# A change to a kernel

A Trainium2 kernel in Tile. Each change is traced through the code before it is run; then its result is given, and at the end why.

## The reference

~~~python
import math
import jax, jax.numpy as jnp
from jax import lax
import numpy as np
D_MODEL = 1024
BATCH = 1
SEQ = 2048
DEPTH = 1
MEM_LEN = 256
ATT_WIDTH = D_MODEL // 2
HEAD_DIM = 64
N_ATT_HEADS = ATT_WIDTH // HEAD_DIM
CONV_WIDTH = D_MODEL - ATT_WIDTH
CONV_K = 3
DILATED_PATTERNS = ((128, 1), (512, 4), (2048, 16))
N_MEM_HEADS = 4
MEM_HEAD_DIM = D_MODEL // N_MEM_HEADS
D_FF = 4 * D_MODEL
NORM_EPS = 1e-6
NEG_INF = -1e30
IN_COLS = 3 * ATT_WIDTH + 3 * CONV_WIDTH
kernel_name = "hybrid_dilated_attn_shortconv_block"
def rms_norm(x, g):
    xf = x.astype(jnp.float32)
    y = xf * lax.rsqrt(jnp.mean(xf * xf, axis=-1, keepdims=True) + NORM_EPS)
    return (y * g.astype(jnp.float32)).astype(x.dtype)
def dilated_window_attention(q, k, v, window, dilation):
    b, s, h, e = q.shape
    steps = window // dilation
    span = steps * dilation
    s_pad = -(-s // span) * span
    nb = s_pad // span
    pad = ((0, 0), (0, s_pad - s), (0, 0), (0, 0))
    def blocks(t):
        return jnp.pad(t, pad).reshape(b, nb, steps, dilation, h, e)
    def with_prev(t):
        prev = jnp.pad(t, ((0, 0), (1, 0), (0, 0), (0, 0), (0, 0), (0, 0)))[:, :-1]
        return jnp.concatenate([prev, t], axis=2)
    qb = blocks(q)
    kk = with_prev(blocks(k))
    vv = with_prev(blocks(v))
    scale = 1.0 / math.sqrt(e)
    scores = jnp.einsum('bnqrhe,bnkrhe->bnrhqk', qb, kk).astype(jnp.float32) * scale
    i = jnp.arange(steps)[:, None]
    j = jnp.arange(2 * steps)[None, :]
    band = (j >= i) & (j <= i + steps)
    has_prev = (jnp.arange(nb) > 0)[:, None, None]
    valid = band[None] & (has_prev | (j[None] >= steps))
    scores = jnp.where(valid[None, :, None, None], scores, NEG_INF)
    lse = jax.nn.logsumexp(scores, axis=-1)
    p = jnp.exp(scores - lse[..., None]).astype(v.dtype)
    o = jnp.einsum('bnrhqk,bnkrhe->bnqrhe', p, vv)
    o = o.reshape(b, s_pad, h, e)[:, :s]
    lse = jnp.transpose(lse, (0, 1, 4, 2, 3)).reshape(b, s_pad, h)[:, :s]
    return o, lse
def short_gated_conv(bg, cg, xc, conv_w):
    u = cg * xc
    up = jnp.pad(u, ((0, 0), (CONV_K - 1, 0), (0, 0)))
    s = u.shape[1]
    conv = sum(up[:, tap:tap + s] * conv_w[tap] for tap in range(CONV_K))
    return bg * conv
def hybrid_mixer(h, w_in, conv_w, g_attn_out, g_conv_out, w_out):
    b, s, _ = h.shape
    proj = h @ w_in
    q, k, v, bg, cg, xc = jnp.split(proj, 6, axis=-1)
    q = q.reshape(b, s, N_ATT_HEADS, HEAD_DIM)
    k = k.reshape(b, s, N_ATT_HEADS, HEAD_DIM)
    v = v.reshape(b, s, N_ATT_HEADS, HEAD_DIM)
    outs, lses = [], []
    for window, dilation in DILATED_PATTERNS:
        o, lse = dilated_window_attention(q, k, v, window, dilation)
        outs.append(o)
        lses.append(lse)
    mix_w = jax.nn.softmax(jnp.stack(lses, axis=0), axis=0)
    attn = jnp.einsum('pbsh,pbshe->bshe', mix_w, jnp.stack(outs, axis=0).astype(jnp.float32))
    attn = attn.astype(h.dtype).reshape(b, s, ATT_WIDTH)
    conv = short_gated_conv(bg, cg, xc, conv_w)
    merged = jnp.concatenate([rms_norm(attn, g_attn_out), rms_norm(conv, g_conv_out)], axis=-1)
    return merged @ w_out
def memory_cross_attention(h, mem_n, w_q_mem, w_kv_mem, w_o_mem):
    b, s, _ = h.shape
    q = (h @ w_q_mem).reshape(b, s, N_MEM_HEADS, MEM_HEAD_DIM)
    kv = mem_n @ w_kv_mem
    k, v = jnp.split(kv, 2, axis=-1)
    k = k.reshape(b, MEM_LEN, N_MEM_HEADS, MEM_HEAD_DIM)
    v = v.reshape(b, MEM_LEN, N_MEM_HEADS, MEM_HEAD_DIM)
    scores = jnp.einsum('bshe,bmhe->bhsm', q, k).astype(jnp.float32) / math.sqrt(MEM_HEAD_DIM)
    p = jax.nn.softmax(scores, axis=-1).astype(v.dtype)
    o = jnp.einsum('bhsm,bmhe->bshe', p, v).reshape(b, s, D_MODEL)
    return o @ w_o_mem
def squared_relu_mlp(h, w_up, w_down):
    a = jax.nn.relu(h @ w_up)
    return (a * a) @ w_down
def setup_inputs(seed: int = 0) -> dict:
    key = jax.random.key(seed)
    ks = jax.random.split(key, 17)
    f32 = jnp.float32
    def dense(k, fan_in, shape, gain=1.0):
        return jax.random.normal(k, shape, f32) * (gain * fan_in ** -0.5)
    def gain(k, n):
        return 1.0 + 0.02 * jax.random.normal(k, (n,), f32)
    return {
        "x": jax.random.normal(ks[0], (BATCH, SEQ, D_MODEL), f32),
        "mem": jax.random.normal(ks[1], (BATCH, MEM_LEN, D_MODEL), f32),
        "g_mix": gain(ks[2], D_MODEL),
        "w_in": dense(ks[3], D_MODEL, (D_MODEL, IN_COLS)),
        "conv_w": dense(ks[4], CONV_K, (CONV_K, CONV_WIDTH)),
        "g_attn_out": gain(ks[5], ATT_WIDTH),
        "g_conv_out": gain(ks[6], CONV_WIDTH),
        "w_out": dense(ks[7], D_MODEL, (D_MODEL, D_MODEL), 0.5),
        "g_xattn": gain(ks[8], D_MODEL),
        "g_mem": gain(ks[9], D_MODEL),
        "w_q_mem": dense(ks[10], D_MODEL, (D_MODEL, D_MODEL)),
        "w_kv_mem": dense(ks[11], D_MODEL, (D_MODEL, 2 * D_MODEL)),
        "w_o_mem": dense(ks[12], D_MODEL, (D_MODEL, D_MODEL), 0.5),
        "g_mlp": gain(ks[13], D_MODEL),
        "w_up": dense(ks[14], D_MODEL, (D_MODEL, D_FF)),
        "w_down": dense(ks[15], D_FF, (D_FF, D_MODEL), 0.5),
        "g_final": gain(ks[16], D_MODEL),
    }
def reference(x, mem, g_mix, w_in, conv_w, g_attn_out, g_conv_out, w_out,
              g_xattn, g_mem, w_q_mem, w_kv_mem, w_o_mem,
              g_mlp, w_up, w_down, g_final):
    for _ in range(DEPTH):
        x = x + hybrid_mixer(rms_norm(x, g_mix), w_in, conv_w, g_attn_out, g_conv_out, w_out)
        x = x + memory_cross_attention(rms_norm(x, g_xattn), rms_norm(mem, g_mem),
                                       w_q_mem, w_kv_mem, w_o_mem)
        x = x + squared_relu_mlp(rms_norm(x, g_mlp), w_up, w_down)
    return rms_norm(x, g_final)
_drawn_inputs = setup_inputs
def setup_inputs(seed=0):
    import zlib
    import numpy as np
    out = dict(_drawn_inputs(seed))
    spreads = {}
    factors = {'g_mix': 3.424,
     'g_attn_out': 8.0,
     'g_conv_out': 8.0,
     'g_xattn': 8.0,
     'g_mem': 8.0,
     'g_mlp': 4.941,
     'g_final': 2.866}
    for name, (base, spread) in spreads.items():
        noise = np.random.default_rng([zlib.crc32(name.encode()), seed]).standard_normal(out[name].shape)
        drawn = base * np.exp(spread * noise) if base else spread * noise
        out[name] = __import__('jax').numpy.asarray(drawn.astype(out[name].dtype))
    for name, factor in factors.items():
        out[name] = (out[name] * factor).astype(out[name].dtype)
    return out
~~~

## The kernel

This version passes the check below. Parts that the changes do not touch are left out, as marked.

~~~python
import concourse.bass as bass
from concourse import mybir
F32 = mybir.dt.float32
F32R = mybir.dt.float32r
AF = mybir.ActivationFunctionType
OP = mybir.AluOpType
AX = mybir.AxisListType
PSUM = bass.MemoryType.PSUM
T, D, FF, J = 2048, 1024, 4096, 256
KC = D // 128
NTB = T // 512
HT = 1024
EPS = 1e-6
NEG = -1e30
QIX = {(pat, l): 2 * pat + l for pat in range(3) for l in range(2)}
NPAGE, NW, NS = 20, 6, 9
def f(ap):
    return ap.bitcast(F32)
class Later:
    def __init__(self):
        self.t, self.n, self.todo = 0, 0, []
    def at(self, d, fn, *args):
        self.todo.append((self.t + d, self.n, fn, args))
        self.n += 1
    def tick(self):
        self.t += 1
        due = sorted(x for x in self.todo if x[0] <= self.t)
        self.todo = [x for x in self.todo if x[0] > self.t]
        for _, _, fn, args in due:
            fn(*args)
    def flush(self):
        while self.todo:
            self.tick()
def body(tc, a, out):
    with tc.manual_schedule():
        _body(tc, a, out)
def _body(tc, a, out):
    nc = tc.nc
    pe, dve, act, pool, sp = nc.tensor, nc.vector, nc.scalar, nc.gpsimd, nc.sync
    cp = tc.alloc_tile_pool(name="const", bufs=1)
    dp = tc.alloc_tile_pool(name="dram", bufs=1, space=bass.MemoryType.DRAM)
    mp = tc.alloc_tile_pool(name="main", bufs=1)
    pp = tc.alloc_tile_pool(name="psum", bufs=1, space=PSUM)
    lt = Later()
    later, tick = lt.at, lt.tick
    def page(shape, dt=F32):
        return mp.tile(shape, dt, name="pg", tag="pg", bufs=NPAGE)
    def w4(shape, dt=F32):
        return mp.tile(shape, dt, name="w4", tag="w4", bufs=NW)
    def s2(shape, dt=F32):
        return mp.tile(shape, dt, name="s2", tag="s2", bufs=NS)
    def bank(shape=(128, 512)):
        return pp.tile(list(shape), F32, name="ps", tag="ps", bufs=8)
    def const(name, shape):
        t = cp.tile(shape, F32, name=name)
        sp.dma_start(t, a[name])
        return t
    vd = dp.tile([3, T, 512], F32, name="vd")
    qkd = dp.tile([4, 8, 128, T], F32, name="qkd")
    cvd = dp.tile([4, 128, T], F32, name="cvd")
    atd = dp.tile([4, 128, T], F32, name="atd")
    x1d = dp.tile([KC, 128, T], F32, name="x1d")
    x2d = dp.tile([KC, 128, T], F32, name="x2d")
    kvd = dp.tile([2, 2, 128, KC, J], F32, name="kvd")
    mzd = dp.tile([4, 2, 3, 2, T], F32, name="mzd")
    btd = dp.tile([4, 3, 2, T], F32, name="btd")
    def split(hi, lo, src, eng=None):
        act.activation(hi, src, AF.Copy)
        (eng or dve).tensor_tensor(lo, src, f(hi), OP.subtract)
    def mm3(ps, items):
        n = len(items)
        for i, (wh, wl, xh, xl) in enumerate(items):
            pe.matmul(ps, wh, xh, start=i == 0, stop=False)
            pe.matmul(ps, wh, xl, start=False, stop=False)
            pe.matmul(ps, wl, xh, start=False, stop=i == n - 1)
    def rsqrt(dst, src, n, width):
        tmp = cp.tile([128, 32], F32, name="tmp", bufs=2)
        ms, s, r, t = (tmp[:, i * n:(i + 1) * n] for i in range(4))
        dve.tensor_scalar(ms, src, 1.0 / width, EPS, OP.mult, OP.add)
        act.activation(s, ms, AF.Sqrt)
        dve.reciprocal(r, s)
        dve.tensor_tensor(t, r, r, OP.mult)
        dve.tensor_tensor(t, t, ms, OP.mult)
        dve.tensor_scalar(t, t, -0.5, 1.5, OP.mult, OP.add)
        dve.tensor_tensor(dst, r, t, OP.mult)
    def rows(acc):
        st = bank()
        n = acc.shape[1] // 128
        for j in range(n):
            pe.matmul(st[:, j:j + 1], acc[:, j * 128:j * 128 + 128], ones, start=True, stop=True)
        return st[:, :n]
    def bcast(r):
        rb = bank()
        n = r.shape[1]
        for j in range(n):
            pe.transpose(rb[:, j * 128:j * 128 + 128], r[:, j:j + 1].to_broadcast([128, 128]), ident)
        return rb[:, :n * 128]
    def rvec():
        return cp.tile([128, 8], F32, name="rvec", bufs=4)
    def addsq(acc, c, eng=None):
        if acc is None:
            acc = s2([128, c.shape[1]])
            act.activation(acc, c, AF.Square)
            return acc
        sq = s2([128, c.shape[1]])
        act.activation(sq, c, AF.Square)
        (eng or pool).tensor_tensor(acc, acc, sq, OP.add)
        return acc
    class Weights:
        def __init__(self, srcs, eng, pair=False, deep=False):
            self.srcs, self.eng, self.pair, self.deep, self.raw, self.hl = srcs, eng, pair, deep, {}, {}
        def load(self, i):
            if i >= len(self.srcs) or i in self.raw:
                return
            if self.pair:
                i -= i % 2
                t = page([128, 2, KC, 128])
                for j in range(2):
                    self.raw[i + j] = t[:, j]
                    sp.dma_start(t[:, j], self.srcs[i + j].rearrange("p (k c) -> p k c", k=KC))
            else:
                self.raw[i] = w4([128, KC, 128])
                sp.dma_start(self.raw[i], self.srcs[i].rearrange("p (k c) -> p k c", k=KC))
        def split(self, i):
            if i < len(self.srcs) and i not in self.hl:
                self.load(i)
                self.hl[i] = w4([128, KC, 128], F32R), w4([128, KC, 128], F32R)
                split(*self.hl[i], self.raw[i], self.eng)
        def get(self, i):
            self.split(i)
            self.load(i + 1)
            self.split(i + 1)
            self.load(i + 2)
            self.load(i + 3)
            if self.pair:
                self.load(i + 4)
            if self.deep:
                self.split(i + 2)
            return self.hl[i]
    xt = {}
    def ld_x(n, pieces=2):
        if n < 8 and n not in xt:
            if n < 2:
                t_ = page([128, KC, 256])
                xt[n] = [t_[:, :4], t_[:, 4:]]
            else:
                xt[n] = [w4([128, 4, 256]) for _ in range(2)]
            if n:
                for i in range(2):
                    sp.dma_start(xt[n][i], a["xT"][:, 4 * i:4 * i + 4, n * 256:n * 256 + 256])
    ld_x(0)
    wvr = [page([128, 4, 512]) for i in range(2)]
    g_mix = cp.tile([128, KC], F32, name="g_mix")
# ... lines 154 to 159 left out
    ones = cp.tile([128, 1], F32, name="ones")
    dve.memset(ones, 1.0)
    dummy = cp.tile([128, 1], F32, name="dummy")
# ... lines 163 to 174 left out
    r1 = cp.tile([128, 16], F32, name="r1")
    r1s = cp.tile([128, 16], F32, name="r1s")
    ss2 = cp.tile([128, 16], F32, name="ss2")
    rc = cp.tile([128, 16], F32, name="rc")
    wv = [[page([128, 4, 512], F32R) for l in range(2)] for i in range(2)]
    H = {}
    rx, rbx, accx = {}, {}, {}
    def xk(n, k):
        return xt[n][k // 4][:, k % 4]
    def stat_sq(n, i):
        if n < 8:
            sq = s2([128, 2, 256])
            act.activation(sq, xt[n][i // 2][:, 2 * (i % 2):2 * (i % 2) + 2], AF.Square)
            accx[n, i] = sq
    def stat_add(n, i):
        if n < 8:
            if i < 3:
                dve.tensor_tensor(accx[n, 0], accx[n, 0], accx[n, i + 1], OP.add)
            else:
                accx[n] = accx[n, 0][:, 0]
                dve.tensor_tensor(accx[n], accx[n], accx[n, 0][:, 1], OP.add)
    def stat_sum(n):
        for i in range(4):
            stat_sq(n, i)
            if i:
                stat_add(n, i - 1)
        stat_add(n, 3)
    def stat_mm(n):
        if n < 8:
            st = rows(accx[n])
            rx[n] = cp.tile([128, 2], F32, name="rx", bufs=4)
            rsqrt(rx[n], st, 2, D)
    def stat_rb(n):
        if n < 8:
            rbx[n] = bcast(rx[n])
    def hslice(k, t0, n, l):
        return H[t0 // 512, k // 4, l][:, k % 4, t0 % 512:t0 % 512 + n]
    def scale_k(n, k):
        if n < 8:
            t0 = n * 256
            for l in range(2):
                if (t0 // 512, k // 4, l) not in H:
                    H[t0 // 512, k // 4, l] = page([128, 4, 512], F32R)
            dve.scalar_tensor_tensor(xk(n, k), xk(n, k), g_mix[:, k:k + 1], rbx[n], op0=OP.mult, op1=OP.mult)
    def split_k(n, k):
        if n < 8:
            split(hslice(k, n * 256, 256, 0), hslice(k, n * 256, 256, 1), xk(n, k), pool)
    def norm_all(n, k0=0, k1=KC):
        for k in range(k0, k1):
            scale_k(n, k)
            split_k(n, k)
    def store_v(b, vs):
        a_, rr = divmod(b, 4)
        sp.dma_start(vd[2, b * 128:b * 128 + 128, :], vs)
        sp.dma_start(vd[1].rearrange("(n rr a u) c -> rr a n u c", n=4, rr=4, a=4)[rr, a_], vs)
        sp.dma_start(vd[0].rearrange("(n r u) c -> r n u c", n=16, r=16)[b], vs)
    def v_block(b, fn=None, *args):
        ps = bank()
        for k in range(KC):
            xh, xl = (hslice(k, b * 128, 128, l) for l in range(2))
            wh, wl = (wv[k // 4][l][:, k % 4] for l in range(2))
            for j, (st_, mv) in enumerate(((xh, wh), (xh, wl), (xl, wh))):
                pe.matmul(ps, st_, mv, start=k == 0 and j == 0, stop=k == KC - 1 and j == 2)
            if fn and k == 3:
                fn(*args)
        return ps
    def v_out(b, ps, scale=1.0):
        vs = s2([128, 512])
        act.activation(vs, ps, AF.Copy, scale=scale)
        later(1, store_v, b, vs)
    def v_outs(n, pss):
        for j in range(2):
            v_out(2 * n + j, pss[j], rx[n][:, j:j + 1])
    XU = {}
    def raw_split(n, k):
        if k == 0:
            XU[n] = [page([128, KC, 256], F32R) for l in range(2)]
        hi, lo = (XU[n][l][:, k] for l in range(2))
        g = g_mix[:, k:k + 1]
        act.activation(hi, xk(n, k), AF.Copy, scale=g)
        dve.scalar_tensor_tensor(lo, xk(n, k), g, f(hi), op0=OP.mult, op1=OP.subtract)
    def raw_v(n, k, pss):
        wh, wl = (wv[k // 4][l][:, k % 4] for l in range(2))
        for j in range(2):
            xh, xl = (XU[n][l][:, k, j * 128:j * 128 + 128] for l in range(2))
            for i, (st_, mv) in enumerate(((xh, wh), (xh, wl), (xl, wh))):
                pe.matmul(pss[j], st_, mv, start=k == 0 and i == 0, stop=k == KC - 1 and i == 2)
    WS = Weights([a["w_in"][i] for i in range(20)], pool)
    pss = [bank(), bank()], [bank(), bank()]
# ... lines 264 to 289 left out
    ps = v_block(4, stat_mm, 3)
# ... lines 291 to 295 left out
    ps = v_block(5, stat_mm, 4)
# ... lines 297 to 312 left out
        ps = v_block(2 * n)
# ... lines 314 to 316 left out
        ps = v_block(2 * n + 1, stat_mm, n + 2)
# ... lines 318 to 335 left out
    def proj(m):
        w = WS.get(m)
        for tb in range(NTB):
            ps = bank()
            mm3(ps, [(w[0][:, k], w[1][:, k], hslice(k, tb * 512, 512, 0), hslice(k, tb * 512, 512, 1))
                     for k in range(KC)])
            yield tb, slice(tb * 512, tb * 512 + 512), ps
            tick()
    def dma(dst, src):
        sp.dma_start(dst, src)
    mem = {}
    def mem_load():
        mem["x"] = page([128, KC, J])
        sp.dma_start(mem["x"], a["memT"])
    def mk(k):
        return mem["x"][:, k]
    def mem_sum():
        acc = None
        for k in range(KC):
            acc = addsq(acc, mk(k), dve)
        mem["acc"] = acc
    def mem_rows():
        st = rows(mem["acc"])
        mem["r"] = rvec()
        rsqrt(mem["r"][:, :2], st, 2, D)
    def mem_scale():
        rb = bcast(mem["r"][:, :2])
        mem["hl"] = [page([128, KC, J], F32R) for l in range(2)]
        for k in range(KC):
            dve.scalar_tensor_tensor(mk(k), mk(k), g_mem[:, k:k + 1], rb, op0=OP.mult, op1=OP.mult)
            split(mem["hl"][0][:, k], mem["hl"][1][:, k], mk(k), pool)
    for pr in range(4):
        for i in range(2):
# ... lines 369 to 373 left out
            if i == 0:
                Q = {(pat, l): page([128, T], F32R) for pat in (0, 1) for l in (0, 1)}
# ... lines 376 to 389 left out
    def conv_rows(tb):
        rsqrt(rc[:, tb * 4:tb * 4 + 4], rows(cacc[tb]), 4, 512)
# ... lines 392 to 394 left out
        for tb, ts, ps in proj(8 + 3 * c):
# ... lines 396 to 399 left out
        for tb, ts, ps in proj(9 + 3 * c):
# ... lines 401 to 408 left out
        for tb, ts, ps in proj(10 + 3 * c):
# ... lines 410 to 418 left out
    K, QT, VT = {}, {}, {}
    def load_q(pr, pat):
        for h in range(2):
            QT[pr, pat, h] = t_ = page([128, T], F32R)
            for l in range(2):
                sp.dma_start(f(t_[l * 64:l * 64 + 64]), qkd[pr, QIX[pat, l], h * 64:h * 64 + 64])
    def load_k(pr, h, i):
        K[pr, h, i] = t_ = page([128, T], F32R)
        src = qkd[pr, 6 + i, h * 64:h * 64 + 64]
        sp.dma_start(f(t_[0:64]), src)
        if pr:
            sp.dma_start(f(t_[64:128]), src)
    def dup_k(h, i):
        dve.tensor_copy(K[0, h, i][64:128], f(K[0, h, i][0:64]))
    def load_v(pr, pat):
        VT[pr, pat] = t_ = page([128, 16, 128])
        sp.dma_start(t_, vd[pat].rearrange("(b q) c -> q b c", q=128)[:, :, pr * 128:pr * 128 + 128])
# ... lines 436 to 440 left out
    def halves(t_, pat):
        if pat == 1:
            return t_.rearrange("p (a h u) -> p h a u", a=4, h=2)
        return t_.rearrange("p (r h u) -> p h r u", r=16, h=2)
    def first(pat, b):
        return pat == 2 or (pat == 1 and b < 4) or (pat == 0 and b == 0)
    def qk(i):
        pr, pat, b = units[i]
        if pat == 2 and b == 0:
            stat[pr] = cp.tile([128, 3, 96], F32, name="stat", bufs=2)
# ... lines 451 to 461 left out
        S = bank()
        Sm = s2([128, 512])
        P = s2([128, 512])
# ... lines 465 to 506 left out
    def kblocks(i):
        pr, pat, b = units[i]
        if first(pat, b):
            return [(0, b)]
        return [(0, b - 4 if pat == 1 else b - 1), (1, b)]
    def tr(i):
        kbs = kblocks(i)
        pt = bank()
        t_ = s2([128, 2, 2, 128])
        for j, (half, _) in enumerate(kbs):
            for h in range(2):
                pe.transpose(pt[:, j * 256 + h * 128:j * 256 + h * 128 + 128],
                             PR[i][:, h * 256 + half * 128:h * 256 + half * 128 + 128], ident)
        w = 256 * len(kbs)
        dve.tensor_copy(t_.rearrange("p i h q -> p (i h q)")[:, :w], pt[:, :w])
        PTT[i] = t_
    def pv(i):
# ... lines 524 to 530 left out
        V = VT[pr, pat]
# ... lines 532 to 547 left out
    def comb_t(pr):
        cb["s"] = ts_ = w4([128, 2, 128])
        for i in range(2):
            tp = bank()[:96, :128]
            pe.transpose(tp, stat[pr][:, 2 * i], ident)
            dve.tensor_copy(ts_[:96, i], tp)
    def comb_st(pr):
        ts_ = cb["s"]
        for i in range(2):
            d = mzd[pr, i]
            for h in range(2):
                sp.dma_start(d[0, h].rearrange("(r b u) -> b r u", r=16, b=16), ts_[h * 16:h * 16 + 16, i])
                sp.dma_start(d[1, h].rearrange("(a b u) -> b a u", a=4, b=16), ts_[32 + h * 16:48 + h * 16, i])
            sp.dma_start(d[2].rearrange("h (b q) -> (h b) q", b=16), ts_[64:96, i])
    def comb_ld(pr):
        cb["w"] = w4([128, 14, 32])
        for i in range(2):
            sp.dma_start(cb["w"][:, i * 3:i * 3 + 3],
                         mzd[pr, i].rearrange("p h t -> p (h t)").rearrange("p (g c) -> g p c", c=32))
    def comb_w(pr, part, eng):
        w = cb["w"]
        M, e, ez = w[:, 12], w[:, 6:9], w[:, 9:12]
# ... lines 570 to 583 left out
    def comb_bt(pr):
        sp.dma_start(btd[pr].rearrange("p h t -> p (h t)").rearrange("p (g c) -> g p c", c=32), cb["w"][:, 6:9])
    def comb_tb(pr, tb, eng, bts):
        ts = slice(tb * 512, tb * 512 + 512)
        N = [NT[pr, i] for i in range(3)]
        for i in range(3):
            eng.tensor_tensor(N[i][:, ts], N[i][:, ts], bts[i], OP.mult)
            if i:
                eng.tensor_tensor(N[0][:, ts], N[0][:, ts], N[i][:, ts], OP.add)
    def comb_ldb(pr, tb, eng, d1, d2):
        ts = slice(tb * 512, tb * 512 + 512)
        b01 = w4([128, 2, 512])
        b2 = w4([128, 2, 512])
        bts = [b01[:, 0], b01[:, 1], b2[:, 0]]
        for h in range(2):
            hs = slice(h * 64, h * 64 + 64)
            sp.dma_start(b01[hs], btd[pr, 0:2, h, ts].unsqueeze(0).to_broadcast([64, 2, 512]))
            sp.dma_start(b2[hs, 0], btd[pr, 2, h:h + 1, ts].to_broadcast([64, 512]))
        later(d1, comb_tb, pr, tb, eng, bts)
        if pr < 3:
            later(d2, dma, atd[pr, :, ts], NT[pr, 0][:, ts])
    def combine(pr):
        last = pr == 3
        eng = dve if last else pool
        for d, fn in zip((1, 1, 4) if last else (1, 2, 4), (comb_t, comb_st, comb_ld)):
# ... lines 609 to 617 left out
    WO = {}
    wraw = {}
    def wo_load(half, j):
        t_ = w4([128, 2, 4, 128])
        for i in range(2):
            wraw[half, 2 * j + i] = t_[:, i]
            sp.dma_start(t_[:, i], a["w_out"][2 * j + i].rearrange("p (k c) -> p k c", k=KC)[:, 4 * half:4 * half + 4])
    def wo_split(half, m, eng=None):
        if m not in WO:
            WO[m] = page([128, 2, KC, 128], F32R)
        ks = slice(4 * half, 4 * half + 4)
        split(WO[m][:, 0, ks], WO[m][:, 1, ks], wraw[half, m], eng)
    yb = {}
    def y_load(i, tb):
        yb[i, tb] = d = {"y": page([128, 4, 512])}
        n = (3, 4)[i]
        sp.dma_start(d["y"][:, :n], (atd, cvd)[i][:n, :, tb * 512:tb * 512 + 512].rearrange("k p t -> p k t"))
        d["k"] = [d["y"][:, k] for k in range(n)]
        if i == 0:
            d["k"].append(NT[3, 0][:, tb * 512:tb * 512 + 512])
        else:
            d["r"] = rc[:, tb * 4:tb * 4 + 4]
    def y_sum(i, tb):
        d = yb[i, tb]
        acc = None
        for k in range(4):
            acc = addsq(acc, d["k"][k], dve)
        d["acc"] = acc
    def y_rows(i, tb):
        d = yb[i, tb]
        st = rows(d["acc"])
        d["r"] = rvec()[:, :4]
        rsqrt(d["r"], st, 4, 512)
    def y_rb(i, tb):
        d = yb[i, tb]
        d["rb"] = bcast(d["r"])
        d["hl"] = [page([128, 4, 512], F32R) for l in range(2)]
    def y_k(i, tb, k, eng):
        d = yb[i, tb]
        y = d["k"][k]
        dve.scalar_tensor_tensor(y, y, g_ac[:, 4 * i + k:4 * i + k + 1], d["rb"], op0=OP.mult, op1=OP.mult)
        split(d["hl"][0][:, k], d["hl"][1][:, k], y, eng)
    def y_scale(i, tb, t0, step=0, eng=pool):
        later(t0, y_rb, i, tb)
        for k in range(4):
            later(t0 + step * (k + 1), y_k, i, tb, k, eng)
    X1 = {}
    def x1_load(tb):
        X1[tb] = [page([128, 4, 512]) for _ in range(2)]
        for i in range(2):
            sp.dma_start(X1[tb][i], a["xT"][:, 4 * i:4 * i + 4, tb * 512:tb * 512 + 512])
    for i in range(2):
        KV = [page([128, KC, J], F32R) for l in range(2)]
# ... lines 671 to 711 left out
    def x1_rows(tb, acc):
        st = rows(acc)
        rsqrt(r1[:, tb * 4:tb * 4 + 4], st, 4, D)
        dve.tensor_scalar(r1s[:, tb * 4:tb * 4 + 4], r1[:, tb * 4:tb * 4 + 4], -1.0 / 16, None, OP.mult)
        dve.tensor_scalar(r1[:, tb * 4:tb * 4 + 4], r1[:, tb * 4:tb * 4 + 4], 1.0 / 16, None, OP.mult)
    KV = {}
    def kv_load(i):
        for l in range(2):
            KV[i, l] = page([128, KC, J], F32R)
            sp.dma_start(f(KV[i, l]), kvd[i, l])
    WS = Weights([a["w_qT"][i] for i in range(8)] + [a["w_o"][i] for i in range(8)], pool, True, True)
    def attn_prep(tb, t0):
        if tb:
            later(t0, y_load, 0, tb)
        later(t0 + 1, y_sum, 0, tb)
        later(t0 + 3, y_rows, 0, tb)
        y_scale(0, tb, t0 + 4)
# ... lines 729 to 775 left out
    A = [[page([128, 2, 1024], F32R) for i in range(4)] for l in range(2)]
    B = [[None] * 4, [None] * 4]
    for h in range(4):
        js = slice(h * J, h * J + J)
        bk = [bank() for i in range(4)]
        for e in range(2):
            wh, wl = WS.get(2 * h + e)
            kh, kl = KV[0, 0][:, 2 * h + e], KV[0, 1][:, 2 * h + e]
            for fc in range(KC):
                ps = bk[fc // 2][:, fc % 2 * J:fc % 2 * J + J]
                for j, (st_, mv) in enumerate(((wh, kh), (wh, kl), (wl, kh))):
                    pe.matmul(ps, st_[:, fc], mv, start=e == 0 and j == 0 and fc % 2 == 0, stop=e == 1 and j == 2,
                              skip_group_check=True)
                if e and fc % 2:
                    for l in range(2):
                        for i in range(2):
# ... lines 792 to 794 left out
                            if l == 0:
                                act.activation(ah, ps, AF.Copy, scale=g)
                            else:
                                dve.scalar_tensor_tensor(al, ps, g, f(ah), op0=OP.mult, op1=OP.subtract)
            tick()
    x1t = {}
    def x1s_load(c):
        if c == 0:
            x1t[c] = [s2([128, 4, 128]) for _ in range(2)]
            for i in range(2):
                sp.dma_start(x1t[c][i], x1d[4 * i:4 * i + 4, :, :128].rearrange("k p t -> p k t"))
        elif c < 16:
            x1t[c] = w4([128, KC, 128])
            sp.dma_start(x1t[c], x1d[:, :, c * 128:c * 128 + 128].rearrange("k p t -> p k t"))
    def x1s_split(c):
        if c == 0:
            raw = x1t[c]
            t_ = page([128, 2, KC, 128], F32R)
            x1t[c] = t_[:, 0], t_[:, 1]
            for i in range(2):
                split(t_[:, 0, 4 * i:4 * i + 4], t_[:, 1, 4 * i:4 * i + 4], raw[i], dve if i else pool)
        elif c < 16:
            raw = x1t[c]
            x1t[c] = w4([128, KC, 128], F32R), w4([128, KC, 128], F32R)
            split(*x1t[c], raw, pool)
    for h in range(4):
        for l in range(2):
            B[l][h] = page([128, 2, 1024], F32R)
        bk = [[bank() for nh in range(2)] for jb in range(2)]
        for e in range(2):
            if (h, e) == (3, 0):
                later(1, x1s_load, 0)
                later(2, x1s_split, 0)
            wh, wl = WS.get(8 + 2 * h + e)
            vh, vl = KV[1, 0][:, 2 * h + e], KV[1, 1][:, 2 * h + e]
            for jb in range(2):
                jl = slice(jb * 128, jb * 128 + 128)
                for nh in range(2):
                    ns = slice(nh * 4, nh * 4 + 4)
                    for j, (st_, mv) in enumerate(((vh, wh), (vh, wl), (vl, wh))):
                        pe.matmul(bk[jb][nh], st_[:, jl], mv[:, ns], start=e == 0 and j == 0, stop=e == 1 and j == 2)
                    if e:
                        cs = slice(nh * 512, nh * 512 + 512)
                        split(B[0][h][:, jb, cs], B[1][h][:, jb, cs], bk[jb][nh])
            tick()
    lt.flush()
    PB, PT5 = {}, {}
    x1s_load(1)
    def scores(c):
# ... lines 844 to 846 left out
        S = [bank(), bank()]
        sm = cp.tile([128, 16], F32, name="small", bufs=3)
        P = [s2([128, 2, J]) for _ in range(2)]
        for n in range(2):
            ns = slice(n * 512, n * 512 + 512)
            mm3(S[n], [(xh[:, k], xl[:, k], A[0][k // 2][:, k % 2, ns], A[1][k // 2][:, k % 2, ns]) for k in range(KC)])
            S4 = S[n].rearrange("p (h j) -> p h j", h=2)
            dve.tensor_reduce(sm[:, 2 * n:2 * n + 2], S4, op=OP.max, axis=AX.X)
            dve.tensor_scalar(sm[:, 4 + 2 * n:6 + 2 * n], sm[:, 2 * n:2 * n + 2], r1s[:, c:c + 1], None, OP.mult)
            for h in range(2):
                act.activation(P[n][:, h], S4[:, h], AF.Exp, bias=sm[:, 4 + 2 * n + h:5 + 2 * n + h], scale=r1[:, c:c + 1],
                               accum_out=sm[:, 8 + 2 * n + h:9 + 2 * n + h])
            dve.reciprocal(sm[:, 12 + 2 * n:14 + 2 * n], sm[:, 8 + 2 * n:10 + 2 * n])
            for h in range(2):
                dve.tensor_scalar(P[n][:, h], P[n][:, h], sm[:, 12 + 2 * n + h:13 + 2 * n + h], None, OP.mult)
        PT5[c] = P
    def trans(c):
        tb, b = divmod(c, 2)
        if b == 0:
            PB[tb] = [page([128, KC, 256], F32R) for l in range(2)]
        bs = slice(b * 128, b * 128 + 128)
        for n in range(2):
            pt = bank((128, 4, 128))
            Pf = PT5[c][n].rearrange("p h j -> p (h j)")
            for i in range(4):
                pe.transpose(pt[:, i], Pf[:, i * 128:i * 128 + 128], ident)
            split(PB[tb][0][:, n * 4:n * 4 + 4, bs], PB[tb][1][:, n * 4:n * 4 + 4, bs], pt)
    def x2_rows(tb, acc):
        st = rows(acc)
        dve.tensor_copy(ss2[:, tb * 2:tb * 2 + 2], st)
    def outp(tb):
        ts = slice(tb * 256, tb * 256 + 256)
        acc = None
        xs = {}
        def ld(m):
            if m < KC:
                xs[m] = s2([128, 2, 256])
                sp.dma_start(xs[m], x1d[m:m + 2, :, ts].rearrange("k p t -> p k t"))
        ld(0)
        for m in range(0, KC, 2):
            ld(m + 2)
            ps = bank()
            for i in range(2):
                mm3(ps[:, i * 256:i * 256 + 256],
                    [(B[0][k // 2][:, k % 2, (m + i) * 128:(m + i) * 128 + 128],
                      B[1][k // 2][:, k % 2, (m + i) * 128:(m + i) * 128 + 128], PB[tb][0][:, k], PB[tb][1][:, k])
                     for k in range(KC)])
            x = xs[m].rearrange("p k t -> p (k t)")
            dve.tensor_tensor(x, ps, x, OP.add)
            for i in range(2):
                acc = addsq(acc, xs[m][:, i])
            later(1, dma, x2d[m:m + 2, :, ts].rearrange("k p t -> p k t"), xs[m])
            tick()
        later(2, x2_rows, tb, acc)
    order = (1, 2, 6, 7, 4, 5, 3)
    X, C, Y, WQ, WP, OP_, S2_ = {}, {}, {}, {}, {}, {}, {}
    ssr, acc_ = {}, {}
    QUAD = [(0, 0), (0, 1), (1, 0), (1, 1)]
    LOOK = 3
    def half(hf, j):
        return slice(hf * HT + j * 512, hf * HT + j * 512 + 512)
    def x_load(hf, i, j):
        X[hf, i, j] = page([128, 4, 512])
        sp.dma_start(X[hf, i, j], x2d[4 * i:4 * i + 4, :, half(hf, j)].rearrange("k p t -> p k t"))
    def x_rs(hf, j):
        ssr[hf, j] = rvec()
        rsqrt(ssr[hf, j][:, :4], ss2[:, hf * 8 + j * 4:hf * 8 + j * 4 + 4], 4, D)
    def x_rb(hf, j):
        ssr["rb", hf, j] = bcast(ssr[hf, j][:, :4])
    def x_scale(hf, j, k):
        x = X[hf, k // 4, j][:, k % 4]
        dve.scalar_tensor_tensor(x, x, g_mlp[:, k:k + 1], ssr["rb", hf, j], op0=OP.mult, op1=OP.mult)
    def y_in(hf, i, j):
        Y[hf, i, j] = page([128, 4, 512])
        sp.dma_start(Y[hf, i, j], x2d[4 * i:4 * i + 4, :, half(hf, j)].rearrange("k p t -> p k t"))
    def w_load(s, i, j):
        if s < 16:
            WQ[s, i, j] = page([128, 4, 512])
            r = s // 2 % 4 * 8 + 4 * i
            sp.dma_start(WQ[s, i, j], a["w_down" if s % 2 else "w_up"][r:r + 4, :, j * 512:j * 512 + 512].rearrange("m p c -> p m c"))
    def w_prep(n):
        if n >= 16 * 28:
            return
        s, r = divmod(n, 28)
        p, m = order[r // 4], r % 4
        a11, a12, a21, a22 = (WQ[s, i, j][:, m] if (s, i, j) in WQ else None for i, j in QUAD)
        if p == 6:
            dve.tensor_tensor(a11, a11, a21, OP.subtract)
            S2_[m] = s2([128, 512])
            dve.tensor_tensor(S2_[m], a22, a11, OP.subtract)
        if p == 5:
            dve.tensor_tensor(a21, a21, a22, OP.add)
        if p == 3:
            dve.tensor_tensor(S2_[m], a12, S2_[m], OP.subtract)
        src = {1: a11, 2: a12, 6: S2_.get(m), 7: a11, 4: a22, 5: a21, 3: S2_.get(m)}[p]
        WP[n] = t_ = w4([128, 2, 4, 128], F32R)
        split(t_[:, 0].rearrange("p k c -> p (k c)"), t_[:, 1].rearrange("p k c -> p (k c)"), src, pool if m % 2 else dve)
    def o_prep(o, k):
        if o >= 16 * 7:
            return
        s, r = divmod(o, 7)
        p, hf = order[r], s // 8
        down = s % 2
        if k == 0:
            OP_[o] = OP_[o - 2] if p == 4 else [page([128, 4, 512], F32R) for l in range(2)]
        hi, lo = (OP_[o][l][:, k] for l in range(2))
        b11, b12, b21, b22 = (C[s - 1, i, j][:, k] if down else X[hf, i, j][:, k] for i, j in QUAD)
        t_ = None
        if p == 6 and down:
            dve.tensor_tensor(b12, b22, b12, OP.subtract)
            dve.tensor_tensor(b11, b11, b12, OP.add)
        elif p in (4, 5) or (p in (6, 7) and not down):
            t_ = s2([128, 512])
            if down:
                dve.tensor_tensor(t_, b21 if p == 4 else b22, b11, OP.subtract)
            elif p == 4:
                dve.tensor_tensor(t_, b21, f(hi), OP.subtract)
                dve.tensor_tensor(t_, t_, f(lo), OP.subtract)
            elif p == 5:
                dve.tensor_tensor(t_, b12, b11, OP.subtract)
            else:
                dve.tensor_tensor(t_, b22, b12, OP.subtract)
                if p == 6:
                    dve.tensor_tensor(t_, t_, b11, OP.add)
        src = {1: b11, 2: b21, 6: b11, 7: b12, 4: None, 5: None, 3: b22}[p] if t_ is None else t_
        split(hi, lo, src, pool if k % 2 else dve)
    DST = {1: (0, 0), 2: (0, 0), 6: (0, 1), 7: (1, 1), 4: (1, 0), 5: (1, 1), 3: (0, 1)}
    DONE = (2, 4, 5, 3)
    bk = {}
    def mlp_mm(n, cols=slice(0, 512), mid=None):
        s, r = divmod(n, 28)
        p, m = order[r // 4], r % 4
        if cols.start == 0:
            if p in (1, 2, 5):
                bk[p, m] = bank()
        ps = bk[{6: 1, 7: 1, 4: 1, 3: 5}.get(p, p), m][:, cols]
        wt, o = WP[n], OP_[n // 4]
        for k in range(4):
            for j, (l, x) in enumerate(((0, 0), (0, 1), (1, 0))):
                pe.matmul(ps, wt[:, l, k], o[x][:, k, cols], start=k == 0 and j == 0 and p in (1, 2, 5),
                          stop=k == 3 and j == 2, skip_group_check=True)
            if mid and k == 1:
                mid()
        return ps
    def up_out(n, ps):
        s, r = divmod(n, 28)
        p, m = order[r // 4], r % 4
        i, j = DST[p]
        if (s, i, j) not in C:
            C[s, i, j] = page([128, 4, 512])
        c = C[s, i, j][:, m]
        if p in (1, 6, 7):
            act.activation(c, ps, AF.Copy)
            return
        if p == 4:
            act.activation(c, ps, AF.Relu)
        else:
            dve.tensor_tensor(c, ps, c, OP.add)
            act.activation(c, c, AF.Relu)
        act.activation(c, c, AF.Square)
    def fin_rows(hf, j):
        st = rows(acc_[hf, j])
        ssr["f", hf, j] = rvec()
        rsqrt(ssr["f", hf, j][:, :4], st, 4, D)
    def fin_rb(hf, j):
        ssr["fb", hf, j] = bcast(ssr["f", hf, j][:, :4])
    def fin_m(hf, j, k):
        y = Y[hf, k // 4, j][:, k % 4]
        dve.scalar_tensor_tensor(y, y, g_fin[:, k:k + 1], ssr["fb", hf, j], op0=OP.mult, op1=OP.mult)
        if k % 4 == 3:
            sp.dma_start(out[k - 3:k + 1, :, half(hf, j)].rearrange("k p t -> p k t"), Y[hf, k // 4, j])
    def final(hf, j):
        later(1, fin_rows, hf, j)
        later(2, fin_rb, hf, j)
        for k in range(KC):
            later(3 + k // 2, fin_m, hf, j, k)
    def down_out(n, ps):
        s, r = divmod(n, 28)
        p, m, hf = order[r // 4], r % 4, s // 8
        i, j = DST[p]
        y = Y[hf, i, j][:, m]
        dve.tensor_tensor(y, ps, y, OP.add)
        if s % 8 == 7 and p in DONE:
            acc_[hf, j] = addsq(acc_.get((hf, j)), y, dve)
            if (p, m) in ((4, 3), (3, 3)):
                final(hf, j)
            if hf == 1 and j == 1:
                act.activation(y, y, AF.Copy, scale=g_fin[:, 4 * i + m:4 * i + m + 1])
    for c in range(16):
        scores(c)
        if c >= 1:
            trans(c - 1)
        if c >= 3 and c % 2 == 1 and c < 15:
            outp((c - 3) // 2)
    later(0, x_rs, 0, 0)
    later(0, x_load, 0, 0, 0)
    later(0, x_load, 0, 1, 0)
    later(0, w_load, 0, 0, 0)
    later(1, trans, 15)
    later(1, x_load, 0, 0, 1)
    later(1, x_load, 0, 1, 1)
    later(2, x_rb, 0, 0)
    for k in range(KC):
        later(2 + k // 4, x_scale, 0, 0, k)
    later(2, w_load, 0, 0, 1)
    later(3, x_rs, 0, 1)
    later(4, x_rb, 0, 1)
    for k in range(KC):
        later(4 + k // 4, x_scale, 0, 1, k)
    for k in range(4):
        later(4 + k, o_prep, 0, k)
    for n in range(LOOK):
        later(5 + n, w_prep, n)
    later(7, w_load, 0, 1, 0)
    later(7, w_load, 0, 1, 1)
    outp(6)
    outp(7)
    def step(n):
        s, r = divmod(n, 28)
        p, m = order[r // 4], r % 4
        w_prep(n + LOOK)
        o_prep(n // 4 + 1, m)
        ps = mlp_mm(n)
        (down_out if s % 2 else up_out)(n, ps)
        if m == 0 and p == 4:
            w_load(s + 1, 0, 0)
        if p == 3 and m == 1:
            w_load(s + 1, 0, 1)
            w_load(s + 1, 1, 0)
            w_load(s + 1, 1, 1)
        if s % 8 == 0 and (p, m) in ((4, 0), (4, 2), (5, 0), (5, 2)):
            y_in(s // 8, *{(4, 0): (0, 0), (4, 2): (1, 0), (5, 0): (0, 1), (5, 2): (1, 1)}[p, m])
        if s == 7:
            if (p, m) == (1, 0):
                for i, j in QUAD:
                    x_load(1, j, i)
                x_rs(1, 0)
                x_rs(1, 1)
            if (p, m) == (6, 0):
                for j in range(2):
                    later(1, x_rb, 1, j)
                    for k in range(KC):
                        later(1 + j * 4 + k // 2, x_scale, 1, j, k)
        tick()
    for n in range(16 * 28 - 1):
        step(n)
    n = 16 * 28 - 1
    bk["st"] = bank()
    rv, sq, rbs = ([mk_() for _ in range(2)] for mk_ in (rvec, lambda: s2([128, 256]), lambda: s2([128, 256])))
    rbp = [None] * 2
    def last_mm(h, mid=None):
        cs = slice(h * 256, h * 256 + 256)
        y = Y[1, 0, 1][:, 3, cs]
        dve.tensor_tensor(y, mlp_mm(n, cs, mid), y, OP.add)
        act.activation(sq[h], y, AF.Square)
    def last_rows(h):
        st = bk["st"]
        for j in range(2):
            c = 2 * h + j
            pe.matmul(st[:, c:c + 1], acc_[1, 1][:, c * 128:c * 128 + 128], ones, start=True, stop=False)
            pe.matmul(st[:, c:c + 1], sq[h][:, j * 128:j * 128 + 128], ones, start=False, stop=True)
        rsqrt(rv[h][:, :2], st[:, 2 * h:2 * h + 2], 2, D)
    def last_rb(h):
        rbp[h] = bcast(rv[h][:, :2])
        act.activation(rbs[h], rbp[h], AF.Copy)
    def last_out(h, *work):
        cs = slice(h * 256, h * 256 + 256)
        hs = slice(HT + 512 + h * 256, HT + 768 + h * 256)
        for (i, j), eng in work:
            for m in (2 * j, 2 * j + 1):
                y = Y[1, i, 1][:, m, cs]
                if (i, m) == (0, 3):
                    dve.scalar_tensor_tensor(y, y, g_fin[:, 3:4], rbp[h], op0=OP.mult, op1=OP.mult)
                else:
                    eng.tensor_tensor(y, y, rbs[h] if eng is pool else rbp[h], OP.mult)
            k = 4 * i + 2 * j
            sp.dma_start(out[k:k + 2, :, hs].rearrange("k p t -> p k t"), Y[1, i, 1][:, 2 * j:2 * j + 2, cs])
    last_mm(0)
    last_mm(1, lambda: last_rows(0))
    last_rb(0)
    last_out(0, ((0, 0), dve), ((1, 0), pool))
    last_rows(1)
    last_rb(1)
    last_out(0, ((0, 1), dve), ((1, 1), pool))
    last_out(1, ((0, 0), dve), ((1, 1), pool), ((0, 1), dve), ((1, 0), dve))
    lt.flush()
    pp.release()
# ... lines 1134 to 1136 left out
def _layouts(inp):
    import numpy as np
    n = {k: np.asarray(v) for k, v in inp.items()}
    u, r = np.meshgrid(np.arange(128), np.arange(16))
    perm = (16 * u + r).reshape(-1)
    o = {}
    def feat(m):
        return np.ascontiguousarray(m.reshape(-1, 128, m.shape[1]).transpose(1, 0, 2))
    def mtiles(w):
        k, m = w.shape
        return np.ascontiguousarray(w.reshape(k // 128, 128, m // 128, 128).transpose(2, 1, 0, 3)
                                    .reshape(m // 128, 128, k))
    def col(g):
        return np.ascontiguousarray(g.reshape(-1, 128).T)
# ... lines 1151 to 1153 left out
    t = mtiles(w)
    order = []
    for i in range(4):
        order += [i, 4 + i]
    for i in range(4):
        order += [16 + i, 20 + i, 12 + i]
    o["w_in"] = np.ascontiguousarray(t[order])
    o["w_v"] = feat(w[:, 1024:1536])
    o["w_out"] = mtiles(n["w_out"])
# ... lines 1163 to 1172 left out
    def mask(qi, ki, kb, cur):
        ok = ((kb == cur - 1) & (ki >= qi)) | ((kb == cur) & (ki <= qi))
        return np.where(ok, np.float32(0), np.float32(NEG)).astype(np.float32)
    ms = []
    q = np.arange(128)
    k = np.arange(256)
    qi1 = (16 * (q % 8) + q // 8)[:, None]
    ki1 = (16 * (k % 8) + k // 16)[None]
    kb1 = ((k // 8) % 2)[None]
    qi2 = (4 * (q % 32) + q // 32)[:, None]
    ki2 = (4 * (k % 32) + k // 64)[None]
    kb2 = ((k // 32) % 2)[None]
    ms = [mask(qi1, ki1, kb1, 1), mask(qi2, ki2, kb2, 1),
          np.where(q[None] <= q[:, None], np.float32(0), np.float32(NEG)).astype(np.float32)]
    o["masks"] = np.ascontiguousarray(np.concatenate(ms, 1))
    return o, perm
def kernel(**inputs):
# ... lines 1190 to 1195 left out
    aps = {n: nc.dram_tensor(n, v.shape, mybir.dt.from_np(v.dtype), kind="ExternalInput").ap()
           for n, v in arrays.items()}
    out = nc.dram_tensor("out_0_dram", (KC, 128, T), F32, kind="ExternalOutput").ap()
    with tile.TileContext(nc) as tc:
# ... lines 1200 to 1206 left out
~~~

## The check

Each version is built for the chip and then run in the instruction-level simulator with its race detector on. The run must end, and the outputs must be finite and agree with the reference within bounds. A version can fail by a data race, a semaphore race, a deadlock, NaN or inf, wrong values, a read of memory that it has not written, or a refusal by the build. The simulator fills memory that was never written with NaN and refuses most reads of bytes that still belong to an earlier tile. Tile gives a tile its slot at its first write; tiles of one tag take their slots in the order in which the code first writes them, while other ready work may be reordered; a deadlock over slots is found when the kernel is built.

## Change 1, to the kernel above

~~~diff
--- before.py
+++ after.py
@@ -899,10 +899,16 @@
             tick()
         later(2, x2_rows, tb, acc)
     order = (1, 2, 6, 7, 4, 5, 3)
-    X, C, Y, WQ, WP, OP_, S2_ = {}, {}, {}, {}, {}, {}, {}
+    X, C, Y, WQ, WP, OP_, S2_, TS = {}, {}, {}, {}, {}, {}, {}, {}
     ssr, acc_ = {}, {}
     QUAD = [(0, 0), (0, 1), (1, 0), (1, 1)]
-    LOOK = 3
+    LOOK = 4
+    W_ENG = (pool, dve, pool, pool)
+    O_ENG = (dve, dve, dve, dve)
+    WSUM = ({3: (-2, -1, 2, 4), 2: (-2, 0, 3, 5), 1: (10, 13, 14, 17), 4: (18, 19, 20, 21)},
+            {3: (-2, -1, 4, 5), 2: (-2, -1, 4, 5), 1: (14, 15, 16, 17), 4: (18, 19, 20, 21)})
+    OSUM = ({3: (7, 7, 8, 8), 4: (11, 11, 12, 12), 1: (15, 15, 16, 16)},
+            {3: (0, 1, 2, 3), 2: (0, 1, 2, 3), 4: (6, 7, 8, 9), 1: (10, 11, 12, 13)})
     def half(hf, j):
         return slice(hf * HT + j * 512, hf * HT + j * 512 + 512)
     def x_load(hf, i, j):
@@ -924,52 +930,80 @@
             WQ[s, i, j] = page([128, 4, 512])
             r = s // 2 % 4 * 8 + 4 * i
             sp.dma_start(WQ[s, i, j], a["w_down" if s % 2 else "w_up"][r:r + 4, :, j * 512:j * 512 + 512].rearrange("m p c -> p m c"))
-    def w_prep(n):
-        if n >= 16 * 28:
-            return
+    def quads(s, m):
+        return (WQ[s, i, j][:, m] for i, j in QUAD)
+    def w_hi(n):
         s, r = divmod(n, 28)
-        p, m = order[r // 4], r % 4
-        a11, a12, a21, a22 = (WQ[s, i, j][:, m] if (s, i, j) in WQ else None for i, j in QUAD)
-        if p == 6:
+        m = r % 4
+        p = order[r // 4]
+        src = S2_[m] if p in (6, 3) else WQ[s, *{1: (0, 0), 2: (0, 1), 7: (0, 0), 4: (1, 1), 5: (1, 0)}[p]][:, m]
+        WP[n] = t_ = w4([128, 2, 4, 128], F32R)
+        hi, lo = (t_[:, l].rearrange("p k c -> p (k c)") for l in range(2))
+        act.activation(hi, src, AF.Copy)
+        WP["lo", n] = lo, src, hi
+    def w_lo(n, eng):
+        lo, src, hi = WP.pop(("lo", n))
+        eng.tensor_tensor(lo, src, f(hi), OP.subtract)
+    def w_sum(s, i, m):
+        a11, a12, a21, a22 = quads(s, m)
+        if i == 3:
             dve.tensor_tensor(a11, a11, a21, OP.subtract)
+        if i == 2:
             S2_[m] = s2([128, 512])
             dve.tensor_tensor(S2_[m], a22, a11, OP.subtract)
-        if p == 5:
+        if i == 1:
             dve.tensor_tensor(a21, a21, a22, OP.add)
-        if p == 3:
+        if i == 4:
             dve.tensor_tensor(S2_[m], a12, S2_[m], OP.subtract)
-        src = {1: a11, 2: a12, 6: S2_.get(m), 7: a11, 4: a22, 5: a21, 3: S2_.get(m)}[p]
-        WP[n] = t_ = w4([128, 2, 4, 128], F32R)
-        split(t_[:, 0].rearrange("p k c -> p (k c)"), t_[:, 1].rearrange("p k c -> p (k c)"), src, pool if m % 2 else dve)
-    def o_prep(o, k):
-        if o >= 16 * 7:
-            return
+    def o_sum(s, i, k):
+        b11, b12, b21, b22 = ((C[s - 1, i_, j][:, k] for i_, j in QUAD) if s % 2 else
+                              (X[s // 8, i_, j][:, k] for i_, j in QUAD))
+        if s % 2:
+            x, y, op, to = {3: (b22, b12, OP.subtract, b12), 2: (b11, b12, OP.add, b11),
+                            4: (b21, b11, OP.subtract, b21), 1: (b22, b11, OP.subtract, b11)}[i]
+        else:
+            x, y, op = {3: (b12, b11, OP.subtract), 4: (b21, b12, OP.subtract), 1: (b22, b12, OP.subtract)}[i]
+            to = TS[s, i, k] = s2([128, 512])
+        dve.tensor_tensor(to, x, y, op)
+    def o_hi(o, k):
         s, r = divmod(o, 7)
-        p, hf = order[r], s // 8
-        down = s % 2
+        p = order[r]
         if k == 0:
-            OP_[o] = OP_[o - 2] if p == 4 else [page([128, 4, 512], F32R) for l in range(2)]
+            OP_[o] = [page([128, 4, 512], F32R) for l in range(2)]
+        if s % 2:
+            src = C[s - 1, *{1: (0, 0), 2: (1, 0), 6: (0, 0), 7: (0, 1), 4: (1, 0), 5: (0, 0), 3: (1, 1)}[p]][:, k]
+        elif p in (7, 4, 5):
+            src = TS[s, {7: 3, 4: 4, 5: 1}[p], k]
+        else:
+            src = X[s // 8, *{1: (0, 0), 2: (1, 0), 6: (0, 1), 3: (1, 1)}[p]][:, k]
         hi, lo = (OP_[o][l][:, k] for l in range(2))
-        b11, b12, b21, b22 = (C[s - 1, i, j][:, k] if down else X[hf, i, j][:, k] for i, j in QUAD)
-        t_ = None
-        if p == 6 and down:
-            dve.tensor_tensor(b12, b22, b12, OP.subtract)
-            dve.tensor_tensor(b11, b11, b12, OP.add)
-        elif p in (4, 5) or (p in (6, 7) and not down):
-            t_ = s2([128, 512])
-            if down:
-                dve.tensor_tensor(t_, b21 if p == 4 else b22, b11, OP.subtract)
-            elif p == 4:
-                dve.tensor_tensor(t_, b21, f(hi), OP.subtract)
-                dve.tensor_tensor(t_, t_, f(lo), OP.subtract)
-            elif p == 5:
-                dve.tensor_tensor(t_, b12, b11, OP.subtract)
-            else:
-                dve.tensor_tensor(t_, b22, b12, OP.subtract)
-                if p == 6:
-                    dve.tensor_tensor(t_, t_, b11, OP.add)
-        src = {1: b11, 2: b21, 6: b11, 7: b12, 4: None, 5: None, 3: b22}[p] if t_ is None else t_
-        split(hi, lo, src, pool if k % 2 else dve)
+        act.activation(hi, src, AF.Copy)
+        OP_["lo", o, k] = lo, src, hi
+    def o_lo(o, k, eng):
+        lo, src, hi = OP_.pop(("lo", o, k))
+        eng.tensor_tensor(lo, src, f(hi), OP.subtract)
+    plan = {}
+    def put(n, *job):
+        plan.setdefault(n, []).append(job)
+    for n in range(16 * 28):
+        put(n - LOOK, w_hi, n)
+        if n % 4 == 0:
+            for k in range(4):
+                put(n - 4 + k // 2, o_hi, n // 4, k)
+    for n in range(16 * 28):
+        put(n - LOOK + 1, w_lo, n, W_ENG[n % 4])
+        if n % 4 == 0:
+            for k in range(4):
+                put(n - 3 + k // 2, o_lo, n // 4, k, O_ENG[k])
+    for s in range(16):
+        at = WSUM[s % 2], OSUM[s % 2]
+        for fn, tab in ((w_sum, WSUM[s % 2]), (o_sum, OSUM[s % 2])):
+            for i, steps in tab.items():
+                for m, d in enumerate(steps):
+                    put(max(28 * s + d, 0), fn, s, i, m)
+    def ahead(n):
+        for fn, *args in plan.pop(n, ()):
+            fn(*args)
     DST = {1: (0, 0), 2: (0, 0), 6: (0, 1), 7: (1, 1), 4: (1, 0), 5: (1, 1), 3: (0, 1)}
     DONE = (2, 4, 5, 3)
     bk = {}
@@ -1053,27 +1087,31 @@
     later(4, x_rb, 0, 1)
     for k in range(KC):
         later(4 + k // 4, x_scale, 0, 1, k)
-    for k in range(4):
-        later(4 + k, o_prep, 0, k)
-    for n in range(LOOK):
-        later(5 + n, w_prep, n)
+    for n in range(-LOOK, 0):
+        later(8 + n, ahead, n)
     later(7, w_load, 0, 1, 0)
     later(7, w_load, 0, 1, 1)
     outp(6)
     outp(7)
+    def x_sum(hf, k):
+        b11, b12, b21, b22 = (X[hf, i, j][:, k] for i, j in QUAD)
+        dve.tensor_tensor(b12, b22, b12, OP.subtract)
+        dve.tensor_tensor(b12, b11, b12, OP.add)
+    for k in range(4):
+        later(1 + k // 2, x_sum, 0, k)
+    pss = {}
+    def done(n):
+        (down_out if n // 28 % 2 else up_out)(n, pss.pop(n))
+    LOADS = {13: (0, 0), 19: (1, 1), 21: (1, 0), 22: (0, 1)}
     def step(n):
         s, r = divmod(n, 28)
         p, m = order[r // 4], r % 4
-        w_prep(n + LOOK)
-        o_prep(n // 4 + 1, m)
-        ps = mlp_mm(n)
-        (down_out if s % 2 else up_out)(n, ps)
-        if m == 0 and p == 4:
-            w_load(s + 1, 0, 0)
-        if p == 3 and m == 1:
-            w_load(s + 1, 0, 1)
-            w_load(s + 1, 1, 0)
-            w_load(s + 1, 1, 1)
+        if n:
+            done(n - 1)
+        ahead(n)
+        pss[n] = mlp_mm(n)
+        if r in LOADS:
+            w_load(s + 1, *LOADS[r])
         if s % 8 == 0 and (p, m) in ((4, 0), (4, 2), (5, 0), (5, 2)):
             y_in(s // 8, *{(4, 0): (0, 0), (4, 2): (1, 0), (5, 0): (0, 1), (5, 2): (1, 1)}[p, m])
         if s == 7:
@@ -1087,10 +1125,14 @@
                     later(1, x_rb, 1, j)
                     for k in range(KC):
                         later(1 + j * 4 + k // 2, x_scale, 1, j, k)
+                for k in range(4):
+                    later(10 + k, x_sum, 1, k)
         tick()
     for n in range(16 * 28 - 1):
         step(n)
     n = 16 * 28 - 1
+    done(n - 1)
+    ahead(n)
     bk["st"] = bank()
     rv, sq, rbs = ([mk_() for _ in range(2)] for mk_ in (rvec, lambda: s2([128, 256]), lambda: s2([128, 256])))
     rbp = [None] * 2
~~~

### Trace

1. Hunks in order. (a) Adds dict `TS`, `LOOK` 3→4, and the tables `W_ENG`, `O_ENG`, `WSUM`, `OSUM`. (b) Replaces `w_prep`/`o_prep` by `w_hi`, `w_lo`, `w_sum`, `o_sum`, `o_hi`, `o_lo` and a `plan` keyed by step. Tags touched: `w4` (6 slots), `s2` (9), `pg` (20). `OP_` for p=4 is no longer a reuse of `OP_[o - 2]`. (c) Startup calls `ahead(-4..-1)` at ticks 4..7, `x_sum` rewrites `X[hf,0,1]`, evacuation moves one step later through `pss`/`done`, and weight loads move to r = 13, 19, 21, 22. (d) s=7 schedules `x_sum` for half 1. (e) The tail adds `done(n - 1)` and `ahead(n)`.

2. Positions: r 0-3 is p=1, 4-7 p=2, 8-11 p=6, 12-15 p=7, 16-19 p=4, 20-23 p=5, 24-27 p=3. Inside one `ahead`, the order is all his, then los, then sums, because that is the `put` order. `w_hi(n)` falls at n-4 and `w_lo` at n-3.

3. Is a weight rewritten between its hi and its lo, or used before its sum? For p=1, hi is at -4+m and lo at -3+m. `WSUM` 3 on even s is at -2, -1, 2, 4, against los at -3, -2, -1, 0, so each is later. Odd s has -2, -1, 4, 5, also later. Sum 2 follows sum 3 at the same or a later step (-2, 0, 3, 5), and p=6 reads `S2_` at 4..7; m=3 is 5 before 7. p=7 reads a11 at 8+m. Sum 1 (10, 13, 14, 17) precedes the p=5 his at 16..19: m=3 is 17 before 19, m=0 is 10 before 16. Odd s has 14..17. Sum 4 at 18+m precedes the p=3 his at 20+m and follows the p=6 los at 5+m. All weight values equal the old ones.

4. Does `S2_[0]` of s+1 (r=26) replace one still needed? The last p=3 lo is w_lo at 21+m, at most 24, and the AP is held in `WP["lo", n]`. No overlap.

5. At s=0 the clip `max(28 * s + d, 0)` puts sum 3 m=0,1 and sum 2 m=0,1 at step 0. Their four `WQ[0,..]` tiles are loaded by tick 7, and outp(6) plus outp(7) give eight ticks, so they exist. Within step 0, sum 3 entries are put before sum 2 entries. p=1 los fall at -3..0; m=2,3 are summed only at 2 and 4.

6. Down operands. The old sequence was b12=b22-b12, b11+=b12, then p=4 b21-b11, p=5 b22-b11. `OSUM[1]` 3 and 2 run at 0..3, 4 at 6..9, 1 at 10..13. `C[s-1,0,1][:,3]` comes from the last step of s-1; `step` runs `done(n - 1)` before `ahead(n)`, so it is written before sum 3. p=1 los are at -3, -3, -2, -2, before sum 2. p=6 his at 4, 4, 5, 5 and los at 5, 5, 6, 6 lie between sum 2 and sum 1. p=2 los end at 2 and sum 4 starts at 6. p=4 reads b21 from 12, p=5 reads b11 from 16, after 13. `C(1,0)` is complete at `done(19)` in step 20, before p=2's read at step 0 of the next s. Closed by the table.

7. Up operands. `x_sum` gives b12' = b11 + b22 - b12. p=6 reads (0,1), that is b12'. `OSUM[0]` 3 gives b12'-b11 = b22-b12, the old p=7 value. 4 gives b21-b12', the old p=4 value. 1 gives b22-b12' = b12-b11, the old p=5 value. Sums at 7,7,8,8 / 11,11,12,12 / 15,15,16,16 meet his at 8,8,9,9 / 12,12,13,13 / 16,16,17,17. Each k is one step ahead.

8. Is `x_sum` on time, and once per half? Half 0: registered after outp(7), delays 1 and 2, so it runs at the ends of steps 0 and 1; first use of (0,1) is step 4. `x_scale` had finished at tick 5. Half 1: registered at s=7, r=8, delays 10..13, so ends of steps 17..20; the last `x_scale` delay is 1+4+3=8, end of step 15. First half-1 read is at r=24 of s=7. p=1 and p=2 do not read (0,1).

9. Startup. `ahead(-4)` at tick 4 reads `X[0,0,0]` (k 0,1), scaled at tick 2, and `WQ[0,0,0]`, loaded at 0. `w_hi(4)` at step 0 needs `WQ[0,0,1]`, loaded at tick 2. Later keys: the largest lo key is 444, and no s=16 job is planned.

10. `w4`: at step n, tile n+4 is written before `mlp_mm(n)`, so n..n+4 are live, 5 of 6. At tick 4 the `x1t` tiles are past their last reader, scores(15).

11. `s2`: even s holds 4 `S2_` plus at most 4 `TS` (written 7-8, last read 9-10; the next group starts at 11), so 8 of 9. On s=7 and s=15: 4 `S2_`, two accumulators and one square make at most 7. At step 0, two `S2_` join the tail of outp(7): acc and a few `xs`, under 9.

12. Pages: X 4, WQ 4, OP 4, C 4, Y 4 = 20 exactly. Does any load come early? a11's last reader is `w_lo(15)` at step 12, load at 13. a22's is sum 1 at 17, load at 19. a21's is the lo at 20, load at 21. a12's is sum 4 at 21, load at 22, after `ahead`. `quads` still slices a11 after its release, but a slice no instruction reads is not an access. `OP_[o+1]` is allocated at step 4o, after `mlp_mm(4o-1)`, the last reader of `OP_[o-1]`. So two pairs live, for p=4 too. `C[s-2]` is last read by a lo at r=22 of s-1, before C[s] starts at step 1. `X[0]` is last read at s=6, r=22, before `x_load(1, ...)` at s=7. The last of half 0's Y is stored early in s=8, before `y_in` at r=16. At startup the two `OP_` pages come at tick 4, as before, and the pages for `OP_[1]` at step 0 follow outp(7), which frees the B pages. Every slot wait points at an earlier-written instruction, so no cycle forms.

13. PSUM. Evacuation of n falls in step n+1 before `mlp_mm(n+1)`. The bank `bk[1, m]` is next written at least four steps later (p=6 after 8, p=7, p=4 after 4), so the reader precedes the accumulation, and Tile puts the semaphore between them. The PSUM page says matmuls without `first_mm` add where the bit is set and that VectorE and ScalarE reads or writes leave bits alone; `start` flags are unchanged. Banks: 4 of `bk[1]` or `bk[5]`, one in flight, at most two broadcast or row banks: below 8. At the p=4/p=5 edge `done(19)` reads `bk[1,3]` before the first `bk[5]` bank.

14. Operand legality: the GpSimd los read `src` and `hi`, all SBUF, never PSUM. The Trainium skill's SBUF page warns of DVE and GpSimd blocking each other on the shared port, which costs time only. `to` written in place over one input (`b12`, `b11`, `b21`) has identical addresses, the form the old lines used.

15. Tail. `done(446)` runs before `last_mm`, so `acc_[1, 1]` holds all but the m=3 slice that `last_rows` adds through `sq`. For n=447 `bk[5, 3]` exists, and no `pss` entry is pending. `final(1, 0)` was set at step 20 of s=15 with delays up to 6, inside the loop. The new name `pss` replaces a tuple whose earlier users have already run. `done` is defined before `step`.

16. Weighing: values and orders agree at first, middle and last trips. The riskiest new access is down sum 3 reading `C[s-1,0,1]` at step 0 of s, closed by `done(n - 1)` ahead of `ahead(n)`; next is the 20-page total, closed by the load steps 13, 19, 21, 22. The star inside a subscript needs a recent Python, a small remaining risk. The forecast is a pass.

Verdict before the run: it passes the check (chance of passing: 88 in 100).

### Result

The version passed the check.

## Why change 1 passed

A near version gave wrong values:

~~~text
output 0 (1, 2048, 1024): relative error 6.947e-01 (under 2e-2 is asked for); farthest at (0, 1588, 784): 7.184763431549072 for -8.551484107971191
~~~

From that version to this one:

~~~diff
--- before.py
+++ after.py
@@ -1099,5 +1099,5 @@
         dve.tensor_tensor(b12, b11, b12, OP.add)
     for k in range(4):
-        later(8 + k, x_sum, 0, k)
+        later(1 + k // 2, x_sum, 0, k)
     pss = {}
     def done(n):
~~~

The change stores b11 + b22 - b12 in place, and the p=6, p=7, p=4 and p=5 operands of the up phase rely on it. `x_sum` rewrites `X[hf, 0, 1]`; `o_hi` for p=6 reads it at steps 4, 4, 5, 5, and `OSUM[0]` entry 3 reads it at 7, 7, 8, 8. Tile orders accesses as the code issues them, so a late rewrite is no race: it quietly gives the earlier readers the old b12.

`later(1 + k // 2, x_sum, 0, k)` fires at the ends of steps 0 and 1, after the last `x_scale` at startup and before step 4.

The near version had `later(8 + k, x_sum, 0, k)`, which fires at the ends of steps 7 to 10. The p=6 operands were then plain b12, and p=7 got b12 - b11 instead of b22 - b12, for s=0 only. The p=4 and p=5 sums, from step 11 on, were right. The message fits: finite values, relative error 6.947e-01. By the printed `perm`, token 1588 = 16·99 + 4 is column 4·128 + 99 = 611, inside half 0; that the columns follow `perm` is likely, since the input lines are left out.

The deciding rule comes from the code: the issue order of an in-place write and its readers.

On a chip. No chip run of this version is shown, and a pass in the simulator leaves that open.

The trace in hindsight. The forecast was right. Step 8 decided it: "ends of steps 0 and 1; first use of (0,1) is step 4"; step 7 supplies the algebra, and step 8 itself the startup scaling ("`x_scale` had finished at tick 5").

One false step, 16: "down sum 3 reading `C[s-1,0,1]` at step 0 of s, closed by `done(n - 1)` ahead of `ahead(n)`". `OSUM[1]` entry 3 is (0, 1, 2, 3), so step 0 reads only k=0, evacuated by `done` in step 25 of the previous s; k=3, evacuated in step 0, is read at step 3. The order of the two calls does not decide that access; the near version failed at `x_sum`, which step 16 does not name.

The result settles, for the check, the page total of step 12, the `s2` estimate "under 9" of step 11 and the starred subscripts.

To carry over. When a change replaces a temporary by an in-place rewrite run through a delayed job, convert the delay to a step number and compare it with the first reader's step, for the first use as well as for later ones.
